# A change to a kernel

A Trainium2 kernel in raw Bass. Each change is traced through the code before it is run; then its result is given, and at the end why.

## The inputs

From the reference program:

~~~python
D_MODEL = 1024
BATCH = 1
SEQ = 256
DEPTH = 4
DEC_BATCH = 8
DEC_SEQ = 8
PAST_LEN = 2048
PAGE_SIZE = 128
N_MIXERS = 3
LAYER_MIXER = tuple(i % N_MIXERS for i in range(DEPTH))
N_RWKV = LAYER_MIXER.count(0)
N_MLA = LAYER_MIXER.count(1)
N_GDN = LAYER_MIXER.count(2)
N_VRES = max(N_RWKV - 1, 0)
NORM_EPS = 1e-6
RW_N = 64
RW_H = D_MODEL // RW_N
RW_DECAY_LORA = 64
RW_A_LORA = 64
RW_V_LORA = 32
RW_G_LORA = 160
RW_LNX_EPS = 64e-5
MLA_H = 16
MLA_NOPE = 64
MLA_ROPE = 32
MLA_V = 64
MLA_Q_LORA = 512
MLA_KV_LORA = 256
MLA_SCALE = (MLA_NOPE + MLA_ROPE) ** -0.5
ROPE_THETA = 10000.0
Q_BLOCK = 128
GDN_QK_H = 8
GDN_V_H = 16
GDN_DK = 128
GDN_DV = 128
GDN_QK_DIM = GDN_QK_H * GDN_DK
GDN_V_DIM = GDN_V_H * GDN_DV
GDN_CONV_DIM = 2 * GDN_QK_DIM + GDN_V_DIM
GDN_IN = GDN_CONV_DIM + GDN_V_DIM + 2 * GDN_V_H
GDN_CONV = 4
GDN_CHUNK = 64
D_FF = 2816
FFN_CONV = 3
kernel_name = 'hybrid_rwkv7_mla_gdn_convffn_step'
~~~

## The kernel

This version passes the check below. Parts that the changes do not touch are left out, as marked.

~~~python
from contextlib import ExitStack
import numpy as np
import concourse.bass as bass
from concourse import mybir
F32 = mybir.dt.float32
I32 = mybir.dt.int32
ALU = mybir.AluOpType
ACT = mybir.ActivationFunctionType
AX = mybir.AxisListType
P = 128
D, SEQ, DEC, STEPS = 1024, 256, 8, 8
DEPTH, DFF = 4, 2816
NT = SEQ + DEC * STEPS
MT = D // P
FT = DFF // P
BLK = MT * NT
DOWN_ROWS = [(0, 8), (8, 8), (16, 6)]
NS = 4
SLOT = 2048
# ... lines 20 to 73 left out
        at, out, off = {}, [], 0
# ... lines 75 to 84 left out
PARAM_ROWS = [("norm_w", 128), ("rw_mu", 96), ("rw_w0", 16), ("rw_a0", 16), ("rw_kk", 16), ("rw_ka", 16),
# ... lines 86 to 92 left out
SHARED = {
    "products": "out_done half_done rkv_done lora1_done lora2_done up_done min_done q_done kn_done v_done ql_done qrs_done "
                "swapped gin_done vs_done",
    "turned": "pro_turned late_turned tail_turned shift_turned y_turned gtail_turned tok_turned ukt_done ctok_done",
# ... lines 97 to 106 left out
    "norm_rstd": "rstd_ln rstd",
    "squares": "sq kk_sq y_sq mla_sq l2_sq",
    "rows_copied": "tail_rows shift_rows gtail_rows y_rows",
    "products_copied": "rkv lora_copied lora2_out q_raw kn ukt ctok vtok ql qrs z_out vs",
# ... lines 111 to 122 left out
    "prologue": "pro_copied eps params2",
    "late_states": "late_copied",
    "rwkv_mix": "shift_kept dx_run dx",
# ... lines 126 to 162 left out
    def to(self, name, step, n=1):
        sem = SEMAPHORE_OF.get(name, name)
        self.count[sem] = self.count.get(sem, 0) + n
        self.found[name, step] = self.count[sem]
        return self.sem(sem), n
    def at(self, name, step):
        return self.sem(SEMAPHORE_OF.get(name, name)), (self.values[name, step] if self.values else 1)
def build(nc, io, values, layers=DEPTH):
    ctx = ExitStack()
    with ctx:
        sig = Signals(nc, ctx, values)
        to, at = sig.to, sig.at
# ... lines 175 to 184 left out
        shift_state = sb("shift_state", [P, P])
        X = sb("x", [P, MT, NT])
        H = sb("h", [P, MT, NT])
        W = sb("weights", [P, NS, SLOT])
        SQ = sb("squares", [P, 4, NT])
        RS = sb("rstd", [P, 2, NT])
        PS = sb("post_scaled", [P, 2, NT])
        SMALL = sb("small", [P, 1936])
        PG = sb("pages", [1, DEC * PAGES], I32)
        AR = (nc.sbuf_usable_end - nc.sbuf_base) // 4 - 32
        A = sb("arena", [P, AR])
# ... lines 196 to 198 left out
        def par(name, i):
            return PT[:, PARAM_AT[name] + i:PARAM_AT[name] + i + 1]
        def block(i):
            return A[:, i * BLK:(i + 1) * BLK].rearrange("p (m t) -> p m t", m=MT)
        def flat(i):
            return A[:, i * BLK:(i + 1) * BLK]
        def arena(off, *dims):
            n = int(np.prod(dims))
            assert off + n <= AR, (off, n, AR)
            ap = A[:, off:off + n]
            if len(dims) == 2:
                ap = ap.rearrange("p (a b) -> p a b", a=dims[0])
            if len(dims) == 3:
                ap = ap.rearrange("p (a b c) -> p a b c", a=dims[0], b=dims[1])
            if len(dims) == 4:
                ap = ap.rearrange("p (a b c d) -> p a b c d", a=dims[0], b=dims[1], c=dims[2])
            return ap
# ... lines 216 to 219 left out
        def slot_view(i, k, n):
            return W[:, i % NS, 0:k * n].rearrange("p (k n) -> p k n", k=k)
# ... lines 222 to 225 left out
        def add_rows(key, parts, p0=0):
            i = len(plan)
            loads, off = [], 0
            for src in parts:
                r, n = src.shape
                loads.append((W[p0:p0 + r, i % NS, off:off + n], src))
                off += n
            plan.append((key, loads))
        for l in range(layers):
            if l in rw_of:
                ri = rw_of[l]
# ... lines 237 to 255 stand in the diff
            elif l == 1:
                for c in range(3):
                    add_weight(("min", c), io["mla_w_in"][0], 8, c * 256, c * 256 + 256)
                src = io["mla_w_in"][0][:, 768:800].rearrange("(k p) n -> p k n", p=P)
                plan.append((("min", 3), [(slot_view(len(plan), 8, P)[:, :, 32 * j:32 * j + 32], src) for j in range(4)]))
                for c in range(4):
# ... lines 262 to 282 left out
            for c in range(4):
                for part, (k0, k) in enumerate(DOWN_ROWS):
                    add_weight(("down", l, c, part), io["ffn_w_down"][l], k, c * 256, c * 256 + 256, k0=k0)
        where = {key: i for i, (key, _) in enumerate(plan)}
        weight_used = {}
        banks = {"n": 0, "ring": list(range(8)), "free": [[] for _ in range(8)], "of": {}}
        def bank(pe, key, *read_by, which=None):
            b = banks["ring"][banks["n"] % len(banks["ring"])] if which is None else which
            banks["n"] += which is None
            for step in banks["free"][b]:
                pe.wait_ge(*at(*step))
            banks["free"][b] = read_by
            banks["of"][key] = b
            return psum[b][:, :]
        def of(key):
            return psum[banks["of"][key]][:, :]
        def mm(pe, out, lhsT, rhs, first, last):
            return pe.matmul(out, lhsT, rhs, start=first, stop=last, skip_group_check=True)
# ... lines 301 to 305 left out
        def pe_first_tiles(pe, q, banks_of, lhsT, done):
# ... lines 307 to 309 left out
            outs = [bank(pe, *b) for b in banks_of]
            for k in range(MT):
                pe.wait_ge(*at("h_raw", (q, k)))
                for i, ps in enumerate(outs):
                    ins = mm(pe, ps[:, 0:NT], lhsT(i, k), H[:, k, :], k == 0, k == 7)
# ... lines 315 to 320 left out
        def dve_scale_h(dve, q, last):
            dve.wait_ge(*at("rstd", q))
            for m in range(MT):
                dve.wait_ge(*at(*(("h_raw_used", (q, m)) if m < 7 else last)))
                dve.tensor_tensor(H[:, m, :], H[:, m, :], RS[:, 1, :], ALU.mult).then_inc(*to("h", (q, m)))
        def x_step(q, m):
            return ("x", (-1, 3 + m // 4 * 3 - 1)) if q == 0 else ("x", (q - 1, m))
        def pe_norm(pe, q):
            ps = bank(pe, ("norm", q), ("rstd_ln", q))
            if q % 2 or q in DEFERRED:
                pe.wait_ge(*at("added", (q, 6)))
                mm(pe, ps[:, 0:NT], ones, RS[:, 0, :], True, False)
# ... lines 333 to 338 left out
        def pool_squares(pool, q):
            pool.wait_ge(*at("sq", (q, 0)))
            for m in range(1, 7):
# ... lines 342 to 344 left out
                pool.tensor_tensor(RS[:, 0, :], SQ[:, 0, :] if m == 1 else RS[:, 0, :], SQ[:, m % 4, :], ALU.add)\
# ... lines 346 to 355 left out
        def act_rstd(act, q, scale):
            act.wait_ge(*at("sq_summed", (q, 7)))
            act.activation(RS[:, 0, :], of(("norm", q))[:, 0:NT], ACT.Ln, bias=EB[:, 0:1], scale=scale)\
               .then_inc(*to("rstd_ln", q))
            act.wait_ge(*at("rstd_ln", q))
            act.activation(RS[:, 1, :], RS[:, 0, :], ACT.Exp, scale=-0.5).then_inc(*to("rstd", q))
        def act_pre_norm(act, q):
            for m in range(MT):
                act.wait_ge(*at(*x_step(q, m)))
                if q in DEFERRED:
                    act.activation(H[:, m, :], X[:, m, :], ACT.Copy, scale=par("norm_w", q * 8 + m))\
                       .then_inc(*to("h_raw", (q, m)))
                    act_square(act, m, X[:, m, :], ("sq", (q, m)),
                               lambda n: ("added", (q, max(n, 1))) if n < 7 else ("sq_summed", (q, 7)))
                else:
                    act_square(act, m, X[:, m, :], ("sq", (q, m)), lambda n: ("sq_summed", (q, n)))
# ... lines 372 to 374 left out
        def dve_pre_norm(dve, q):
            dve.wait_ge(*at("rstd", q))
            for m in range(MT):
                dve.scalar_tensor_tensor(out=H[:, m, :], in0=X[:, m, :], scalar=par("norm_w", q * 8 + m),
                                         in1=RS[:, 1, :], op0=ALU.mult, op1=ALU.mult).then_inc(*to("h", (q, m)))
        def act_outputs(act, q, stored=None):
            for m in range(MT):
# ... lines 382 to 384 left out
                act.activation(H[:, m, :], of(("out", q, m))[:, 0:NT], ACT.Copy).then_inc(*to("out", (q, m)))
# ... lines 386 to 388 left out
        def dve_post_norm(dve, q, out=None):
            dve.wait_ge(*at("rstd", q))
            for m in range(MT):
                dve.wait_ge(*at(*(out(m) if out else ("out", (q, m)))))
                dve.scalar_tensor_tensor(out=PS[:, m % 2, :], in0=H[:, m, :], scalar=par("norm_w", q * 8 + m),
                                         in1=RS[:, 1, :], op0=ALU.mult, op1=ALU.mult).then_inc(*to("post", (q, m)))
                dve.wait_ge(*at("post", (q, m)))
                dve.tensor_tensor(X[:, m, :], X[:, m, :], PS[:, m % 2, :], ALU.add).then_inc(*to("x", (q, m)))
        def weight(pe, key):
            i = where[key]
            pe.wait_ge(*at(f"slot{i % NS}", key))
            return i % NS
        def pe_out_as_ready(pe, q, keys, ready, rhs):
            ws = [W[:, weight(pe, key), :] for key in keys]
            outs = [bank(pe, ("out", q, m), ("out", (q, m))) for m in range(2 * len(keys))]
            for n in range(MT):
                pe.wait_ge(*at(*ready(n)))
                for m, ps in enumerate(outs):
# ... lines 407 to 409 left out
            for c, key in enumerate(keys):
                weight_used[key] = ("out_done", (q, 2 * c + 1))
        def pe_out(pe, q, keys, k, ready, rhs, c0=0):
            for c, slot_keys in enumerate(keys, c0):
                two = len(slot_keys) == 1 and k == 8
                for j in range(2 if two else 1):
# ... lines 416 to 418 left out
                    for key in slot_keys:
                        w = W[:, weight(pe, key), :]
                        for kt in range(k):
# ... lines 422 to 428 left out
                            if kt == k - 1 and key != slot_keys[-1]:
                                ins.then_inc(*to("half_done", (q, m)))
                                weight_used[key] = ("half_done", (q, m))
                    ins.then_inc(*to("out_done", (q, m)))
                    weight_used[slot_keys[-1]] = ("out_done", (q, m))
# ... lines 434 to 442 left out
        HN = NT // 2
# ... lines 444 to 484 left out
        def mixes(eng, names, dst, b1, b2, key):
# ... lines 486 to 488 left out
            eng.tensor_tensor(t1, b12, b11, ALU.subtract).then_inc(*to(mix1, key))
            eng.tensor_tensor(t3, b12, b22, ALU.subtract).then_inc(*to(mix3, key))
            eng.wait_ge(*at(mix1, key))
            eng.tensor_tensor(t2, b22, t1, ALU.subtract).then_inc(*to(mix2, key))
            eng.wait_ge(*at(mix2, key))
            eng.tensor_tensor(t4, b21, t2, ALU.subtract).then_inc(*to(mix4, key))
        PRODUCTS = ("m1", "m6", "m5", "m7", "m2", "m3", "m4")
        def operands(key, b1, b2, mix):
            (a11, a12, a21, a22), (s1, s2, s3, s4) = quarters(key)
            first, last = slice(0, HN), slice(HN, NT)
# ... lines 499 to 503 left out
        UP_MIX = {"m6": "mix2", "m5": "mix1", "m7": "mix3", "m4": "mix4"}
        DOWN_MIX = {"m6": "pmix2", "m5": "pmix1", "m7": "pmix3", "m4": "pmix4"}
# ... lines 506 to 553 left out
        def pe_fast_down(pe, l, c):
# ... lines 555 to 557 left out
            def ready(part, step):
                if c:
                    return []
                first = [("hff", (l, sum(DOWN_ROWS[part]) - 1))] if step == "m1" else []
# ... lines 562 to 574 left out
        def dve_fast_out(dve, pair, before):
# ... lines 576 to 581 left out
            dve.tensor_tensor(U2, fa[:, HN:NT], S1C[c % 2], ALU.subtract).then_inc(*to("u2", pair))
# ... lines 583 to 587 left out
            dve.tensor_tensor(H[:, 2 * c + 1, HN:NT], fb[:, 0:HN], VV, ALU.add).then_inc(*to("c22", pair))
            dve.wait_ge(*at("m3", pair))
            dve.tensor_tensor(H[:, 2 * c, 0:HN], fc[:, 0:HN], S1C[c % 2], ALU.add).then_inc(*to("c11d", pair))
            dve.wait_ge(*at("tt", pair))
            dve.tensor_tensor(H[:, 2 * c, HN:NT], fc[:, HN:NT], TT, ALU.subtract).then_inc(*to("c12", pair))
            dve.wait_ge(*at("m4", pair))
            dve.tensor_tensor(H[:, 2 * c + 1, 0:HN], fd[:, 0:HN], VV, ALU.add).then_inc(*to("c21", pair))
# ... lines 595 to 657 left out
        def pe_tails(pe, l):
            for g, (first, n) in enumerate([(0, 4), (4, 3)]):
                ps = bank(pe, ("tail", l, g), ("tail_rows", (l, g)))
                for i in range(first, first + n):
# ... lines 662 to 664 left out
                    ins = pe.transpose(ps[0:b - a, (i - first) * P:(i - first + 1) * P], TAIL[:, a:b], ident)
                ins.then_inc(*to("tail_turned", (l, g)))
        def act_ffn(act, l):
# ... lines 668 to 675 left out
            def states(s):
                for n in (2 * s, 2 * s + 1):
# ... lines 678 to 680 left out
                    st = ffn_state[:, :].rearrange("p (b j m) -> p b j m", b=DEC, j=2)[:, :, :, half * FT + m]
                    act.activation(sample_window(n % 4)[:, :, 0:2], st, ACT.Copy).then_inc(*to("xp_state", (l, half, m)))
            def first_taps(s):
                for n in (2 * s, 2 * s + 1):
# ... lines 685 to 689 left out
                    act.activation(tap_bank(l, n), XP[:, n % 4, 2:338], ACT.Identity,
                                   scale=par("ffn_conv_w", (l * 3 + 2) * 44 + half * FT + m),
                                   bias=par("ffn_conv_b", l * 44 + half * FT + m)).then_inc(*to("tap2", (l, half, m)))
# ... lines 693 to 767 left out
        def pool_ffn(pool, l):
            pool.wait_ge(*at("rstd", 4 * l + 2))
# ... lines 770 to 785 left out
        def dve_ffn(dve, l):
# ... lines 787 to 789 left out
            for n in range(4):
# ... lines 791 to 793 left out
                dve.tensor_tensor(XP[:, n, 2:258], ps[:, 0:SEQ], RS[:, 1, 0:SEQ], ALU.mult)
                dve.tensor_tensor(sample_window(n)[:, :, 2:10], sample(ps[:, SEQ:NT]), sample(RS[:, 1, SEQ:NT]), ALU.mult)\
# ... lines 796 to 798 left out
            mixes(dve, DVE_MIX, UMIX, H[:, 0:4, :], H[:, 4:8, :], ("up", l))
# ... lines 800 to 812 left out
            def conv(n):
                c, half, j, m = order[n]
                w = lambda tap: par("ffn_conv_w", (l * 3 + tap) * 44 + half * FT + m)
# ... lines 816 to 832 left out
            for s in range(1, len(UP) + 1):
# ... lines 834 to 836 left out
                if key:
# ... lines 838 to 842 left out
                    dve.tensor_tensor(U2, fb[:, 0:HN], S1C[s % 2], ALU.subtract).then_inc(*to("u2", key))
# ... lines 844 to 855 left out
                if key:
                    dve.wait_ge(*at("m3", key))
                    last_half(2 * s, "c12", key, fb[:, 2 * HN:3 * HN], TT, ALU.subtract)
                    dve.wait_ge(*at("m4", key))
                    dve.tensor_tensor(XP[:, (2 * s + 1) % 4, 2:2 + HN], fd[:, 0:HN], U2, ALU.add).then_inc(*to("c21", key))
            for c in range(4):
# ... lines 862 to 869 stand in the diff
        late = [(what, g[i:i + 4]) for what, g in zip(("par", "gdn", "ffn"), late) for i in range(0, len(g), 4)]
        def param_segments():
            row = 0
            for name, n in PARAM_ROWS:
                done = 0
# ... lines 875 to 888 left out
        def act_loads(act):
            act.dma_start(C[:, 0:2 * P], io["const"][:, 0:2 * P]).then_inc(*to("const_in", 0, 16))
            for name, first, r, tile, p0 in param_segments():
                if tile < EARLY:
                    act.dma_start(stage_par[p0:p0 + r, tile, :], stored_rows(name)[first:first + r, :])\
                       .then_inc(*to("param_in", 0, 16))
            act.dma_start(stage_shift, stored_rows("state_rwkv_shift")).then_inc(*to("param_in", 0, 16))
            act.dma_start(C[:, 2 * P:NCONST], io["const"][:, 2 * P:NCONST]).then_inc(*to("const_rest", 0, 16))
        def act_late_loads(act):
            for name, first, r, tile, p0 in param_segments():
                if tile >= EARLY:
                    act.dma_start(stage_par[p0:p0 + r, tile, :], stored_rows(name)[first:first + r, :])\
# ... lines 901 to 905 left out
        def pe_prologue(pe):
# ... lines 907 to 916 left out
            ps = bank(pe, ("pro", 6), ("pro_copied", 6))
            pe.wait_ge(*at("param_in", 0))
            for i in range(EARLY):
                pe.transpose(ps[:, i * P:i * P + P], stage_par[:, i, :], ident)
            pe.transpose(ps[:, EARLY * P:EARLY * P + P], stage_shift, ident).then_inc(*to("pro_turned", 6))
        def dve_prologue(dve):
            dve.memset(EB[:, 0:1], EPS)
            dve.memset(EB[:, 1:2], LNX_EPS).then_inc(*to("eps", 0))
            for g in range(6):
# ... lines 926 to 928 left out
                dve.tensor_copy(X[:, 4 * half:4 * half + 4, t * P:t * P + n],
# ... lines 930 to 933 left out
            dve.tensor_copy(shift_state[:, :], ps[:, EARLY * P:EARLY * P + P]).then_inc(*to("pro_copied", 6))
            dve.wait_ge(*at("pro_copied", 6))
# ... lines 936 to 942 left out
        def late_tile(kind, i):
            if kind == "par":
                r = NPARAM - 9 * P if i == 9 else P
                return stage_par[0:r, i, :], r
            return stage_state[:, i, :], P
        def pe_late_states(pe):
            pe.wait_ge(*at("late_in", 0))
            for g, (what, tiles) in enumerate(late):
                ps = bank(pe, ("late", g), ("late_copied", g))
                for n, tile in enumerate(tiles):
# ... lines 953 to 955 left out
        def act_late_states(act):
            for g, (what, tiles) in enumerate(late):
                act.wait_ge(*at("late_turned", g))
                first, n = tiles[0][1], len(tiles)
                if what == "par":
                    dst = PT[:, first * P:min(first * P + n * P, NPARAM)]
                elif what == "gdn":
                    dst = gdn_state[:, (first - 22) * P:(first - 22 + n) * P]
                else:
                    dst = stage_state[:, first:first + n, :].rearrange("p i r -> p (i r)")
# ... lines 966 to 972 left out
        def pe_final(pe):
            q = 4 * layers - 1
            for g in range(6):
# ... lines 976 to 978 left out
                for i in range(4):
# ... lines 980 to 982 left out
                    ins = pe.transpose(ps[0:n, i * P:(i + 1) * P], X[:, m, t * P:t * P + n], ident)
# ... lines 984 to 996 left out
        BA, BB, BK, BV, BR, BG, BBON, B7, B8, B9, B10 = range(11)
# ... lines 998 to 1001 left out
        SHR = SMALL[0:72, 1808:1936]
        u0 = 7 * BLK
        U = 2304
        h_flat = H[:, :, :].rearrange("p m t -> p (m t)")
# ... lines 1006 to 1013 left out
        RHS = halves[0][:, 256:512].rearrange("p (u n) -> p u n", u=4)
        SAB = halves[1][:, 0:256].rearrange("p (u n) -> p u n", u=4)
        MG = halves[1][:, 256:512].rearrange("p (u n) -> p u n", u=4)
        def heads(ap3):
            return ap3[0:64, :, 0:64], ap3[64:128, :, 64:128]
# ... lines 1019 to 1036 stand in the diff
                pe.wait_ge(*at("mixed", (l, 3, k)))
                ins = mm(pe, psw[0:64, 0:NT], w1[:, k * 64:k * 64 + 64], XM[3][:, k, :], k == 0, k == 7)
                if k == 7:
                    ins.then_inc(*to("lora1_done", (l, "w")))
                pe.wait_ge(*at("mixed", (l, 4, k)))
                ins = mm(pe, psa[64:P, 0:NT], a1[:, k * 64:k * 64 + 64], XM[4][:, k, :], k == 0, k == 7)
            ins.then_inc(*to("lora1_done", (l, "a")))
            for name in "wa":
                weight_used[(name + "1", l)] = ("lora1_done", (l, name))
            w = W[:, weight(pe, ("g1", l)), :]
            for part, n in enumerate((P, 32)):
                ps = bank(pe, ("lora1", l, "g", part), ("lora_copied", (l, "g")))
                for k in range(MT):
                    if part == 0:
                        pe.wait_ge(*at("mixed", (l, 5, k)))
                    ins = mm(pe, ps[0:n, 0:NT], w[:, k * 160 + part * P:k * 160 + part * P + n], XM[5][:, k, :], k == 0, k == 7)
            ins.then_inc(*to("lora1_done", (l, "g")))
            weight_used[("g1", l)] = ("lora1_done", (l, "g"))
            def lora2_wa():
                w2, a2 = (W[:, weight(pe, (name + "2", l)), :] for name in "wa")
# ... lines 1057 to 1063 left out
                for name in "wa":
                    weight_used[(name + "2", l)] = ("lora2_done", (l, name, MT - 1))
            def lora2(name):
                w = W[:, weight(pe, (name + "2", l)), :]
# ... lines 1068 to 1076 left out
                weight_used[(name + "2", l)] = ("lora2_done", (l, name, m))
            def project(i, columns):
                for c in columns:
                    key = ("rkv", l, i, c)
                    w = W[:, weight(pe, key), :]
                    for j in range(2):
                        m = 2 * c + j
                        ps = bank(pe, ("rkv", l, i, m), ("rkv", (l, i, m)))
                        for k in range(MT):
                            if c == 0 and j == 0:
                                pe.wait_ge(*at("mixed", (l, i, k)))
                            ins = mm(pe, ps[:, 0:NT], w[:, k * 256 + j * P:k * 256 + j * P + P], XM[i][:, k, :],
                                     k == 0, k == 7)
# ... lines 1090 to 1097 stand in the diff
                w = W[:, weight(pe, ("v1", l)), :]
                ps = bank(pe, ("lora1", l, "v", 0), ("lora_copied", (l, "v")))
                for k in range(MT):
# ... lines 1101 to 1114 stand in the diff
                pe.wait_ge(*at("kk_sq", (l, m)))
                mm(pe, ps[:, 0:NT], onesB, SQ[:, m % 4, :], True, True).then_inc(*to("kk_summed", (l, m)))
            project(0, range(1, 3))
            bonus(0)
            bonus(1)
            project(0, range(3, 4))
# ... lines 1121 to 1130 left out
                mm(pe, ps[:, 0:NT], onesB, SQ[:, m % 4, :], True, True).then_inc(*to("yvar", (l, m)))
            pe_out_as_ready(pe, q + 1, [("wo", l, c) for c in range(2)], lambda n: ("y_gated", (l, n)), lambda n: block(BA)[:, n, :])
            pe_out(pe, q + 1, [[("wo", l, c)] for c in range(2, 4)], 8, lambda n: [], lambda n: block(BA)[:, n, :], 2)
            pe_norm(pe, q + 1)
        def act_rwkv(act, l):
            ri, q = rw_expect(l)
# ... lines 1137 to 1149 stand in the diff
                for m in tiles:
                    act.wait_ge(*at("rkv_done", (l, i, m)))
                    act.activation(block(projections[i])[:, m, :], of(("rkv", l, i, m))[:, 0:NT], ACT.Copy)\
                       .then_inc(*to("rkv", (l, i, m)))
            def lora2_out(*names):
                for m, name in ((m, name) for m in range(MT) for name in names):
                    act.wait_ge(*at("lora2_done", (l, name, m)))
                    src = of(("lora2", l, name, m))[:, 0:NT]
                    if name == "g":
                        ins = act.activation(block(BG)[:, m, :], src, ACT.Copy)
                    else:
                        dst, bias = {"w": (BR, NW0 + ri * 8), "a": (BB, NA0 + ri * 8), "v": (BBON, NV0)}[name]
# ... lines 1162 to 1167 stand in the diff
                    ins = act.activation(mids["a"], of(("lora1", l, "a", 0))[64:P, 0:NT], ACT.Copy)
                elif name == "w":
                    ins = act.activation(mids["w"], of(("lora1", l, "w", 0))[0:64, 0:NT], ACT.Exp, scale=scale)
                else:
                    act.activation(MID[:, 3, :], of(("lora1", l, "g", 0))[:, 0:NT], ACT.Exp, scale=scale)
# ... lines 1173 to 1195 stand in the diff
            copy_out(1, range(5, 8))
            for m in range(4):
                act.wait_ge(*at("kkr", (l, m)))
                act_square(act, m, block(BA)[:, m, :], ("kk_sq", (l, m)), lambda n: ("kk_summed", (l, n)))
            act.activation(flat(B8), flat(B7), ACT.Exp, scale=-1.0).then_inc(*to("decay_inv", l))
            if l == 0:
                act.wait_ge(*at("ffn_state_t", 0))
            copy_out(0, range(2))
            for m in range(4, MT):
                act.wait_ge(*at("kkr", (l, m)))
                act_square(act, m, block(BA)[:, m, :], ("kk_sq", (l, m)), lambda n: ("kk_summed", (l, n)))
# ... lines 1207 to 1210 left out
            act.activation(flat(B7), flat(B7), ACT.Exp).then_inc(*to("decay", l))
            copy_out(0, range(2, 8))
# ... lines 1213 to 1221 left out
            act_outputs(act, q + 1, ("shift_stored", l))
        def kk_rstd(act, l, m):
# ... lines 1224 to 1226 left out
            act.activation(block(BBON)[:, m, :], of(("kkss", l, m))[:, 0:NT], ACT.Ln, bias=EB[:, 0:1])\
               .then_inc(*to("kk_ln", (l, m)))
            act.wait_ge(*at("kk_ln", (l, m)))
            act.activation(block(BBON)[:, m, :], block(BBON)[:, m, :], ACT.Exp, scale=-0.5)\
               .then_inc(*to("kk_rstd", (l, m)))
        def y_rstd(act, l, m):
            act.wait_ge(*at("yvar", (l, m)))
            act.activation(block(B7)[:, m, :], of(("yvar", l, m))[:, 0:NT], ACT.Ln, bias=EB[:, 1:2], scale=1.0 / 64)\
               .then_inc(*to("y_ln", (l, m)))
            act.wait_ge(*at("y_ln", (l, m)))
            act.activation(block(B7)[:, m, :], block(B7)[:, m, :], ACT.Exp, scale=-0.5)\
# ... lines 1238 to 1257 stand in the diff
                    if last is not None:
                        dve.wait_ge(*(at("rkv_done", (l, last, 7)) if last < 3 else at("lora1_done", (l, "rkvwag"[last]))))
# ... lines 1260 to 1268 stand in the diff
                    dve.tensor_scalar(v, v, 1.0, None, ALU.add).then_inc(*to("mid_sum", (l, name)))
                dve.wait_ge(*at("mid_sum", (l, name)))
                for v in views:
                    ins = dve.reciprocal(v, v)
                if name == "w":
                    ins.then_inc(*to("mid_recip", l))
# ... lines 1275 to 1277 left out
            def sigmoid(b, name, step):
                dve.wait_ge(*at("lora2_out", (l, name, 7)))
                dve.tensor_scalar(flat(b), flat(b), 1.0, None, ALU.add).then_inc(*to("sig_sum", (l, name)))
                dve.wait_ge(*at("sig_sum", (l, name)))
                dve.reciprocal(flat(b), flat(b)).then_inc(*to(step, l))
                dve.wait_ge(*at(step, l))
# ... lines 1284 to 1292 stand in the diff
            mix(0)
            dve.wait_ge(*at("log_decay", l))
            dve.wait_ge(*at("mixed", (l, 0, 7)))
            for m in range(MT):
                ins = dve.tensor_tensor_scan(block(B7)[:, m, :], const("seg64"), block(BR)[:, m, :], 0.0, ALU.mult, ALU.add)
            ins.then_inc(*to("log_sum", l))
            dve.wait_ge(*at("log_sum", l))
            dve.tensor_copy(GE[:, :, 4:12], block(B7)[:, :, SEQ + 7::8]).then_inc(*to("log_end", l))
            dve.tensor_tensor(flat(BR), flat(B7), flat(BR), ALU.subtract).then_inc(*to("log_prev", l))
            dve.wait_ge(*at("log_end", l))
            dve.wait_ge(*at("log_prev", l))
            for b in (B7, BR):
                part = block(b)[:, :, SEQ:NT].rearrange("p m (b s) -> p m b s", b=DEC)
                ins = dve.tensor_tensor(part, part, GE[:, :, 4:12].unsqueeze(3).broadcast_to([P, MT, DEC, 8]), ALU.subtract)
            ins.then_inc(*to("log_ref", l))
            for m in range(MT):
                ins = dve.tensor_scalar(H[:, m, :], block(BB)[:, m, :], par("rw_ka", ri * 8 + m),
                                        PX[:, OMKA + ri * 8 + m:OMKA + ri * 8 + m + 1], ALU.mult, ALU.add)
            ins.then_inc(*to("k_gain", l))
            if ri:
                sigmoid(BBON, "v", "v_sig")
                dve.wait_ge(*at("v_first_in", 0))
                dve.tensor_tensor(flat(BA), flat(BA), flat(BV), ALU.subtract).then_inc(*to("v_diff", l))
                dve.wait_ge(*at("v_diff", l))
                dve.tensor_tensor(flat(BA), flat(BA), flat(BBON), ALU.mult).then_inc(*to("v_part", l))
                dve.wait_ge(*at("v_part", l))
                dve.tensor_tensor(flat(BV), flat(BV), flat(BA), ALU.add).then_inc(*to("v_mixed", l))
                dve.wait_ge(*at("v_mixed", l))
            for m in range(MT):
                dve.wait_ge(*at("rkv", (l, 1, m)))
                dve.tensor_scalar(block(BA)[:, m, :], block(BK)[:, m, :], par("rw_kk", ri * 8 + m), None, ALU.mult)\
# ... lines 1324 to 1326 left out
            h_rows = H[:, :, :].rearrange("p m t -> p (m t)")
            dve.tensor_tensor(flat(BK), flat(BK), h_rows, ALU.mult).then_inc(*to("k_mod", l))
            def bonus_in(m):
                dve.wait_ge(*at("rkv", (l, 0, m)))
                dve.scalar_tensor_tensor(out=H[:, m, :], in0=block(B10)[:, m, :],
                                         scalar=par("rw_rk", ri * 8 + m), in1=block(BK)[:, m, :],
                                         op0=ALU.mult, op1=ALU.mult).then_inc(*to("rk", (l, m)))
            def decayed(m):
                dve.wait_ge(*at("rk", (l, m)))
                dve.tensor_tensor(block(BK)[:, m, :], block(BK)[:, m, :], block(B8)[:, m, :], ALU.mult)
                dve.tensor_tensor(block(BR)[:, m, :], block(B10)[:, m, :], block(B7)[:, m, :], ALU.mult)\
                   .then_inc(*to("prepared", (l, m)))
            def bonus_out(m):
                dve.wait_ge(*at("bonus_summed", (l, m)))
                dve.tensor_tensor(block(BBON)[:, m, :], of(("bonus", l, m))[:, 0:NT], block(BV)[:, m, :], ALU.mult)\
# ... lines 1342 to 1346 left out
            dve.tensor_tensor(flat(BA), flat(BA), flat(BBON), ALU.mult).then_inc(*to("kk", l))
            dve.wait_ge(*at("kk", l))
            dve.tensor_tensor(flat(BB), flat(BA), flat(BB), ALU.mult).then_inc(*to("b", l))
            dve.wait_ge(*at("b", l))
            dve.wait_ge(*at("decay_prev", l))
            dve.scalar_tensor_tensor(out=flat(BA), in0=flat(BA), scalar=-1.0, in1=flat(BR), op0=ALU.mult,
                                     op1=ALU.mult).then_inc(*to("a_decayed", l))
            dve.wait_ge(*at("decay_inv", l))
            dve.tensor_tensor(flat(BB), flat(BB), flat(B8), ALU.mult)
            dve.wait_ge(*at("decay", l))
            dve.tensor_copy(GE[:, :, 0:4], block(B7)[:, :, 63:SEQ:64]).then_inc(*to("a_scaled", l))
# ... lines 1358 to 1373 left out
            for m in range(MT):
                dve.wait_ge(*at("y_rstd", (l, m)))
                t = block(B8)[:, m, :]
                dve.tensor_tensor(t, block(BR)[:, m, :], block(B7)[:, m, :], ALU.mult).then_inc(*to("y1", (l, m)))
                dve.wait_ge(*at("y1", (l, m)))
                dve.tensor_scalar(t, t, par("rw_lnx_w", ri * 8 + m), par("rw_lnx_b", ri * 8 + m), ALU.mult, ALU.add)\
                   .then_inc(*to("y2", (l, m)))
                dve.wait_ge(*at("y2", (l, m)))
                dve.tensor_tensor(t, t, block(BBON)[:, m, :], ALU.add).then_inc(*to("y3", (l, m)))
                dve.wait_ge(*at("y3", (l, m)))
                dve.tensor_tensor(block(BA)[:, m, :], t, block(BG)[:, m, :], ALU.mult).then_inc(*to("y_gated", (l, m)))
# ... lines 1385 to 1404 left out
        def ea_r(tile, t0):
            return A[:, BA * BLK:BA * BLK + 2 * BR * BLK].rearrange("p (x n) -> p x n", x=2)[:, :, tile * NT + t0:tile * NT + t0 + 64]
# ... lines 1407 to 1439 left out
        SIN = [by.rearrange("p (g n) -> p g n", g=4) for by in
               [SMALL[:, 96 + 512 * i:608 + 512 * i] for i in range(3)] + [h_flat[:, 2048:2560]]
               + [arena(BB * BLK + 4096 + 512 * i, 512) for i in range(4)]]
        M0 = [arena(BB * BLK + 512 * i, 512) for i in range(4)]
        VM = [arena(BB * BLK + 2048 + 512 * i, DEC, 64) for i in range(2)]
        SAM = [arena(BB * BLK + 3072 + 512 * i, DEC, 64) for i in range(2)]
# ... lines 1446 to 1460 left out
        def pool_rwkv_chunks(pool, l):
# ... lines 1462 to 1467 left out
            def sample_ends(s):
                by_half(EA[s], block(BA)[:, 4 * s:4 * s + 4, SEQ:NT])
# ... lines 1470 to 1483 left out
        def sp_rwkv_states(sp, l):
            ri = rw_of[l]
            quarters = [(c, side) for c in range(2) for side in range(2)]
            def rows(ap, j, c, side):
                return ap[ri][c::2, 2 * j + side].rearrange("g v k -> v g k")
# ... lines 1489 to 1500 left out
            if ri == 0:
                sp.wait_ge(*at("v_first_stored", 0))
# ... lines 1503 to 1601 left out
        def pe_rwkv_chunks(pe, l):
# ... lines 1603 to 1606 left out
            for g in range(5):
                for lev in levels(2 * g):
                    first, second = group_steps(g, lev)
# ... lines 1610 to 1708 left out
        def act_prompt_state(act, l, j):
            ri, u = rw_of[l], j % 2
# ... lines 1711 to 1717 left out
        def act_rwkv_chunks(act, l):
# ... lines 1719 to 1723 left out
            for g in range(5):
                for lev in levels(2 * g):
                    first, second = group_steps(g, lev)
# ... lines 1727 to 1761 left out
        def dve_level(dve, l, n, lev):
# ... lines 1763 to 1772 left out
            first = 64 if lev == levels(n)[-1] else 0
# ... lines 1774 to 1799 left out
        def dve_rwkv_chunks(dve, l):
# ... lines 1801 to 1803 left out
            for g in range(5):
                for lev in levels(2 * g):
                    first, second = group_steps(g, lev)
# ... lines 1807 to 1937 left out
        def pe_gdn(pe, l):
# ... lines 1939 to 1993 left out
            for g in range(5):
                for lev in levels(2 * g):
                    first, second = group_steps(g, lev)
# ... lines 1997 to 2016 left out
            def ready(part, step):
                first = [("g_gated", (s, 4 * part + 3)) for s in range(2)] if step == "m1" else []
                mix = UP_MIX if part else DOWN_MIX
# ... lines 2020 to 2055 left out
        def pe_gdn_step(pe, l, n, k):
# ... lines 2057 to 2074 left out
            elif part == 2:
                outs = [bank(pe, ("go", n, c, x), ("go", (n, c, x))) for x in range(2)]
# ... lines 2077 to 2084 left out
                for x, hs in enumerate(sides):
                    mm(pe, outs[x][:, 0:64], GV[hs, u, :], un["aq"][hs, c, :], not c, True).then_inc(*to("go_done", (n, c, x)))
# ... lines 2087 to 2153 left out
        def act_gdn(act, l):
# ... lines 2155 to 2227 left out
            for g in range(5):
                for lev in levels(2 * g):
                    first, second = group_steps(g, lev)
# ... lines 2231 to 2353 left out
        def dve_gdn(dve, l):
# ... lines 2355 to 2439 left out
            for g in range(5):
                for lev in levels(2 * g):
                    first, second = group_steps(g, lev)
# ... lines 2443 to 2565 left out
        def pool_gdn(pool, l):
            pool.wait_ge(*at("rstd", gq))
            pool.memset(MID, 0.0).then_inc(*to("g_zero", 0))
            pool.memset(XG[:, :, 0:3], 0.0)
            for t in range(32):
                if t >= 4:
                    pool.wait_ge(*at("gconv", t - 4))
                st = gdn_state[:, :].rearrange("p (b j m) -> p b j m", b=DEC, j=3)[:, :, :, t]
                pool.tensor_copy(g_window(t % 4)[:, :, 0:3], st).then_inc(*to("gxp_state", t))
# ... lines 2575 to 2690 left out
        def sp_pages(sp, b):
            if b == 0:
                sp.wait_ge(*at("rstd", mq))
# ... lines 2694 to 3051 left out
        def dve_mla(dve, l):
            def raw(m):
                x = CQ[:, m, :] if m < 4 else LT[:, m - 4, :] if m < 6 else KR
                dve.wait_ge(*at("min_done", m))
                dve.tensor_tensor(x, of(("min", m))[:, 0:NT], RS[:, 1, :], ALU.mult).then_inc(*to("min_raw", m))
# ... lines 3057 to 3059 left out
            dve.wait_ge(*at("rstd", mq))
# ... lines 3061 to 3082 left out
            for i in range(MH + 4):
                if i < MH:
# ... lines 3085 to 3094 left out
                    dve.tensor_reduce(MMAX[:, s, 1:2], ps[:, P:384], AX.X, ALU.max).then_inc(*to("p_maxr", h))
# ... lines 3096 to 3110 left out
            for kind, n in mla_order():
# ... lines 3112 to 3121 left out
                elif kind == "score":
# ... lines 3123 to 3126 left out
                    dve.tensor_reduce(SMX[:, g:g + 1], of(("score", b, g)), AX.X, ALU.max).then_inc(*to("s_gmax", (b, g)))
                elif kind == "new":
# ... lines 3129 to 3133 left out
                    dve.tensor_reduce(SMX[:, 4:5], ps, AX.X, ALU.max).then_inc(*to("s_gmax", (b, 4)))
                elif kind == "weigh":
# ... lines 3136 to 3139 left out
                    dve.tensor_reduce(SNM[:, 0:1], SMX, AX.X, ALU.max).then_inc(*to("s_maxr", b))
                    dve.wait_ge(*at("s_maxr", b))
                    dve.tensor_scalar(SNM[:, 1:2], SNM[:, 0:1], -SCALE, None, ALU.mult).then_inc(*to("s_max", b))
                elif kind == "values":
# ... lines 3144 to 3153 left out
                    dve.tensor_reduce(SRC[:, 0:1], SSM, AX.X, ALU.add).then_inc(*to("s_sum", b))
# ... lines 3155 to 3162 left out
        def pool_mla(pool, l):
            pool.wait_ge(*at("rstd", mq))
# ... lines 3165 to 3188 left out
        def _(sp):
            sp_prologue(sp)
            for i, (key, loads) in enumerate(plan):
                if i >= NS:
                    sp.wait_ge(*at(*weight_used[plan[i - NS][0]]))
# ... lines 3194 to 3246 left out
def declare(nc, arrays):
    io = {name: nc.dram_tensor(name, a.shape, mybir.dt.from_np(a.dtype), kind="ExternalInput").ap()
          for name, a in arrays.items()}
    for name, shape in OUTPUTS:
        io[name] = nc.dram_tensor("out_" + name, shape, F32, kind="ExternalOutput").ap()
    io["ffn_state_t"] = nc.dram_tensor("ffn_state_t", (P, DEPTH * 704), F32, kind="Internal").ap()
    io["v_first"] = nc.dram_tensor("v_first", (P, BLK), F32, kind="Internal").ap()
# ... lines 3254 to 3266 left out
~~~

## The check

Each version is built for the chip and then run in the instruction-level simulator with its race detector on. The run must end, and the outputs must be finite and agree with the reference within bounds. A version can fail by a data race, a semaphore race, a deadlock, NaN or inf, wrong values, a read of memory that it has not written, or a refusal by the build. The simulator fills memory that was never written with NaN and refuses most reads of bytes that still belong to an earlier tile.

## Change 1, to the kernel above

~~~diff
--- before.py
+++ after.py
@@ -237,19 +237,20 @@
                 def add_projection(i, columns):
                     for c in columns:
                         add_weight(("rkv", l, i, c), io["rw_wrkv"][ri, i], 8, c * 256, c * 256 + 256)
+                add_projection(2, range(4))
                 add_weight(("w1", l), io["rw_w1"][ri], 8, 0, 64)
                 add_weight(("a1", l), io["rw_a1"][ri], 8, 0, 64)
                 add_weight(("g1", l), io["rw_g1"][ri], 8, 0, 160)
                 add_rows(("w2", l), [io["rw_w2"][ri]])
                 add_rows(("a2", l), [io["rw_a2"][ri]], 64)
+                add_projection(1, range(1))
                 add_rows(("g2", l), [io["rw_g2"][ri, 0:P], io["rw_g2"][ri, P:160]])
-                add_projection(2, range(4))
                 if ri:
                     add_weight(("v1", l), io["rw_v1"][0], 8, 0, 32)
-                add_projection(1, range(1))
+                add_projection(1, range(1, 2))
                 if ri:
                     add_rows(("v2", l), [io["rw_v2"][0]])
-                add_projection(1, range(1, 4))
+                add_projection(1, range(2, 4))
                 add_projection(0, range(4))
                 for c in range(4):
                     add_weight(("wo", l, c), io["rw_wo"][ri], 8, c * 256, c * 256 + 256)
@@ -862,8 +863,8 @@
                 dve_fast_out(dve, ("down", l, c), ("down", l, c - 1) if c else slot_key(l, FASTS[-1]))
             dve_post_norm(dve, q + 1, lambda m: ("c21" if m % 2 else "c12", ("down", l, m // 2)))
         stage_x = arena(0, 3, D)
-        stage_par = arena(2 * BLK, 10, P)
-        stage_shift = arena(2 * BLK + 10 * P, P)
+        stage_par = arena(10 * BLK + 28 * P, 10, P)
+        stage_shift = arena(10 * BLK + 38 * P, P)
         stage_state = arena(10 * BLK, 28, P)
         EARLY = 3
         late = [("par", i) for i in range(EARLY, 10)], [("state", 22 + i) for i in range(6)], [("state", i) for i in range(22)]
@@ -1019,18 +1020,36 @@
         def rw_expect(l):
             return rw_of[l], 4 * l
         projections = [B10, BK, BV]
-        mix_order = [3, 4, 5, 2, 1, 0]
-        mix_slot = {3: B8, 4: B9, 5: BBON, 2: B9, 1: B8, 0: B9}
-        slot_before = {2: 4, 1: 3, 0: 2}
+        mix_order = [2, 3, 4, 5, 1, 0]
+        mix_slot = {2: B9, 3: B8, 4: BA, 5: BBON, 1: B8, 0: B9}
+        slot_before = {1: 3, 0: 2}
         def pe_rwkv(pe, l):
             ri, q = rw_expect(l)
             pe_norm(pe, q)
             if l == 0:
                 pe.wait_ge(*at("const_rest", 0))
+            XM = {i: block(mix_slot[i]) for i in mix_order}
+            first = [W[:, weight(pe, ("rkv", l, 2, c)), :] for c in range(3)]
+            outs = [bank(pe, ("rkv", l, 2, m), ("rkv", (l, 2, m))) for m in range(6)]
+            for k in range(MT):
+                pe.wait_ge(*at("mixed", (l, 2, k)))
+                for m, ps in enumerate(outs):
+                    ins = mm(pe, ps[:, 0:NT], first[m // 2][:, k * 256 + m % 2 * P:k * 256 + m % 2 * P + P], XM[2][:, k, :],
+                             k == 0, k == 7)
+                    if k == 7:
+                        ins.then_inc(*to("rkv_done", (l, 2, m)))
+            for c in range(3):
+                weight_used[("rkv", l, 2, c)] = ("rkv_done", (l, 2, 2 * c + 1))
+            w = W[:, weight(pe, ("rkv", l, 2, 3)), :]
+            for m in (6, 7):
+                ps = bank(pe, ("rkv", l, 2, m), ("rkv", (l, 2, m)))
+                for k in range(MT):
+                    ins = mm(pe, ps[:, 0:NT], w[:, k * 256 + m % 2 * P:k * 256 + m % 2 * P + P], XM[2][:, k, :], k == 0, k == 7)
+                ins.then_inc(*to("rkv_done", (l, 2, m)))
+            weight_used[("rkv", l, 2, 3)] = ("rkv_done", (l, 2, 7))
             ps = bank(pe, ("shift", l), ("shift_rows", l))
             pe.wait_ge(*at("shift_kept", l))
             pe.transpose(ps[0:72, 0:P], SHO, ident).then_inc(*to("shift_turned", l))
-            XM = {i: block(mix_slot[i]) for i in mix_order}
             w1, a1 = (W[:, weight(pe, (name + "1", l)), :] for name in "wa")
             psw, psa = (bank(pe, ("lora1", l, name, 0), ("lora_copied", (l, name))) for name in "wa")
             for k in range(MT):
@@ -1090,8 +1109,8 @@
                         ins.then_inc(*to("rkv_done", (l, i, m)))
                     weight_used[key] = ("rkv_done", (l, i, m))
             lora2_wa()
+            project(1, range(1))
             lora2("g")
-            project(2, range(4))
             if l == 0:
                 pe_late_states(pe)
             if ri:
@@ -1101,14 +1120,14 @@
                     ins = mm(pe, ps[0:32, 0:NT], w[:, k * 32:k * 32 + 32], XM[2][:, k, :], k == 0, k == 7)
                 ins.then_inc(*to("lora1_done", (l, "v")))
                 weight_used[("v1", l)] = ("lora1_done", (l, "v"))
-            project(1, range(1))
+            project(1, range(1, 2))
             if ri:
                 lora2("v")
             def bonus(m):
                 ps = bank(pe, ("bonus", l, m), ("bonus_v", (l, m)))
                 pe.wait_ge(*at("rk", (l, m)))
                 mm(pe, ps[:, 0:NT], onesB, H[:, m, :], True, True).then_inc(*to("bonus_summed", (l, m)))
-            project(1, range(1, 4))
+            project(1, range(2, 4))
             project(0, range(1))
             for m in range(MT):
                 ps = bank(pe, ("kkss", l, m), ("kk_ln", (l, m)))
@@ -1137,13 +1156,6 @@
             act_pre_norm(act, q)
             if l == 0:
                 act_late_loads(act)
-            act.wait_ge(*at("shift_turned", l))
-            act.activation(SHR, of(("shift", l))[0:72, 0:P], ACT.Copy).then_inc(*to("shift_rows", l))
-            act.wait_ge(*at("shift_rows", l))
-            act.dma_start(io["p_rwkv_shift"][ri].rearrange("o (m p) -> (o m) p", p=P), SHR[0:8, :])\
-               .then_inc(*to("shift_stored", l, 16))
-            act.dma_start(io["s_rwkv_shift"][ri].rearrange("b (m p) -> (b m) p", p=P), SHR[8:72, :])\
-               .then_inc(*to("shift_stored", l, 16))
             if ri == 0:
                 act.wait_ge(*at("params2", 0))
             def copy_out(i, tiles):
@@ -1162,6 +1174,17 @@
                         ins = act.activation(block(dst)[:, m, :], src, ACT.Exp, scale=-1.0,
                                              bias=PX[:, bias + m:bias + m + 1])
                     ins.then_inc(*to("lora2_out", (l, name, m)))
+            copy_out(2, range(8))
+            if ri == 0:
+                act.wait_ge(*at("rkv", (l, 2, 7)))
+                act.dma_start(io["v_first"], flat(BV)).then_inc(*to("v_first_stored", 0, 16))
+            act.wait_ge(*at("shift_turned", l))
+            act.activation(SHR, of(("shift", l))[0:72, 0:P], ACT.Copy).then_inc(*to("shift_rows", l))
+            act.wait_ge(*at("shift_rows", l))
+            act.dma_start(io["p_rwkv_shift"][ri].rearrange("o (m p) -> (o m) p", p=P), SHR[0:8, :])\
+               .then_inc(*to("shift_stored", l, 16))
+            act.dma_start(io["s_rwkv_shift"][ri].rearrange("b (m p) -> (b m) p", p=P), SHR[8:72, :])\
+               .then_inc(*to("shift_stored", l, 16))
             for name, scale in (("w", -2.0), ("a", None), ("g", -1.0)):
                 act.wait_ge(*at("lora1_done", (l, name)))
                 if name == "a":
@@ -1173,23 +1196,20 @@
                     ins = act.activation(MID[0:32, 4, :], of(("lora1", l, "g", 1))[0:32, 0:NT], ACT.Exp, scale=scale)
                 ins.then_inc(*to("lora_copied", (l, name)))
             lora2_out("w", "a")
+            copy_out(1, range(2))
             lora2_out("g")
-            copy_out(2, range(8))
             if l == 0:
                 act_late_states(act)
-            if ri == 0:
-                act.wait_ge(*at("rkv", (l, 2, 7)))
-                act.dma_start(io["v_first"], flat(BV)).then_inc(*to("v_first_stored", 0, 16))
-            else:
+            if ri:
                 act.wait_ge(*at("v_first_stored", 0))
                 act.dma_start(flat(BA), io["v_first"]).then_inc(*to("v_first_in", 0, 16))
                 act.wait_ge(*at("lora1_done", (l, "v")))
                 act.activation(mids["v"], of(("lora1", l, "v", 0))[0:32, 0:NT], ACT.Copy)\
                    .then_inc(*to("lora_copied", (l, "v")))
-            copy_out(1, range(2))
+            copy_out(1, range(2, 4))
             if ri:
                 lora2_out("v")
-            copy_out(1, range(2, 5))
+            copy_out(1, range(4, 5))
             act.wait_ge(*at("log_ref", l))
             act.activation(flat(BR), flat(BR), ACT.Exp).then_inc(*to("decay_prev", l))
             act.activation(GE[:, :, 4:12], GE[:, :, 4:12], ACT.Exp).then_inc(*to("decay_end", l))
@@ -1238,20 +1258,32 @@
                .then_inc(*to("y_rstd", (l, m)))
         def dve_rwkv(dve, l):
             ri, q = rw_expect(l)
-            dve_pre_norm(dve, q)
-            dve.wait_ge(*at("h", (q, 7)))
+            dx = block(B7)
+            st = shift_state[:, ri * 64:(ri + 1) * 64].rearrange("p (b m) -> p m b", m=MT)
+            def normed(k):
+                dve.scalar_tensor_tensor(out=H[:, k, :], in0=X[:, k, :], scalar=par("norm_w", q * 8 + k),
+                                         in1=RS[:, 1, :], op0=ALU.mult, op1=ALU.mult).then_inc(*to("h", (q, k)))
+            def mixed(i, k):
+                dve.scalar_tensor_tensor(out=block(mix_slot[i])[:, k, :], in0=dx[:, k, :],
+                                         scalar=par("rw_mu", (ri * 6 + i) * 8 + k), in1=H[:, k, :],
+                                         op0=ALU.mult, op1=ALU.add).then_inc(*to("mixed", (l, i, k)))
+            if l == 0:
+                dve.wait_ge(*at("pro_copied", 6))
+            dve.wait_ge(*at("rstd", q))
+            normed(0)
+            for k in range(MT):
+                dve.wait_ge(*at("h", (q, k)))
+                dve.tensor_tensor(dx[:, k, 1:NT], H[:, k, 0:NT - 1], H[:, k, 1:NT], ALU.subtract).then_inc(*to("dx_run", (l, k)))
+                if k + 1 < MT:
+                    normed(k + 1)
+                dve.wait_ge(*at("dx_run", (l, k)))
+                dve.tensor_scalar(dx[:, k, 0:1], H[:, k, 0:1], -1.0, None, ALU.mult)
+                dve.tensor_tensor(dx[:, k, SEQ::8], st[:, k, :], H[:, k, SEQ::8], ALU.subtract).then_inc(*to("dx", (l, k)))
+                dve.wait_ge(*at("dx", (l, k)))
+                mixed(2, k)
             sho = SHO.rearrange("p (b m) -> p m b", m=MT)
             dve.tensor_copy(sho[:, :, 0:1], H[:, :, 255:256])
             dve.tensor_copy(sho[:, :, 1:9], H[:, :, SEQ + 7::8]).then_inc(*to("shift_kept", l))
-            dx = block(B7)
-            dve.tensor_tensor(dx[:, :, 1:NT], H[:, :, 0:NT - 1], H[:, :, 1:NT], ALU.subtract).then_inc(*to("dx_run", l))
-            dve.wait_ge(*at("dx_run", l))
-            dve.tensor_scalar(dx[:, :, 0:1], H[:, :, 0:1], -1.0, None, ALU.mult)
-            st = shift_state[:, ri * 64:(ri + 1) * 64].rearrange("p (b m) -> p m b", m=MT)
-            if l == 0:
-                dve.wait_ge(*at("pro_copied", 6))
-            dve.tensor_tensor(dx[:, :, SEQ::8], st, H[:, :, SEQ::8], ALU.subtract).then_inc(*to("dx", l))
-            dve.wait_ge(*at("dx", l))
             def mix(*inputs):
                 for i in inputs:
                     last = slot_before[i] if i in slot_before else None
@@ -1260,9 +1292,7 @@
                     if last == 2 and ri:
                         dve.wait_ge(*at("lora1_done", (l, "v")))
                 for k, i in ((k, i) for k in range(MT) for i in inputs):
-                    dve.scalar_tensor_tensor(out=block(mix_slot[i])[:, k, :], in0=dx[:, k, :],
-                                             scalar=par("rw_mu", (ri * 6 + i) * 8 + k), in1=H[:, k, :],
-                                             op0=ALU.mult, op1=ALU.add).then_inc(*to("mixed", (l, i, k)))
+                    mixed(i, k)
             def mid(name, views):
                 dve.wait_ge(*at("lora_copied", (l, name)))
                 for v in views:
@@ -1284,9 +1314,8 @@
             mix(3, 4)
             mix(5)
             mid("w", [mids["w"]])
-            mix(2)
+            mix(1)
             mid("g", [MID[:, 3, :], MID[0:32, 4, :]])
-            mix(1)
             sigmoid(BR, "w", "w_sig")
             dve.tensor_scalar(flat(BR), flat(BR), -float(np.exp(-0.5)), None, ALU.mult).then_inc(*to("log_decay", l))
             sigmoid(BB, "a", "a_sig")
~~~

### Trace

1. Hunks in order.
 - Weight plan: the four `("rkv", l, 2, c)` loads come first. `("rkv", l, 1, 0)` goes between `a2` and `g2`, and c=1 goes between `v1` and `v2`.
 - Staging: `stage_par` and `stage_shift` leave block 2 for `10 * BLK + 28 * P` and `10 * BLK + 38 * P`.
 - Slots: mix 4 moves from B9 to BA, and mix order becomes 2, 3, 4, 5, 1, 0.
 - PE: the value projection opens the layer with six banks at once, then m=6 and 7. Project 1 is split around `lora2("g")` and `v1`.
 - ACT: `copy_out(2)` and the `v_first` store go before the shift rows, and `copy_out(1, ...)` is re-split.
 - DVE: norm, `dx` and mix 2 are fused per tile k, with `shift_kept` after them. `mix(2)` goes, and `mix(1)` precedes `mid("g")`.

2. Weight ring. Plan positions from the layer's start: rkv2 c0..c3 at 0..3, w1 4, a1 5, g1 6, w2 7, a2 8, rkv1 c0 9, g2 10, then (ri) v1 11, rkv1 c1 12, v2 13, rkv1 c2, c3 14, 15, then rkv0. PE takes `first` (0..2), c3, w1/a1, g1, `lora2_wa` (7, 8), `project(1, range(1))` (9), `lora2("g")` (10), v1, `project(1, range(1, 2))`, `lora2("v")`, `project(1, range(2, 4))`. This is the same order. Could a slot reload wait on a later user? Index 4 waits for rkv2 c0, index 9 for a1, index 10 for g1, index 13 for rkv1 c0, all consumed earlier by PE. Each `weight_used` for c<3 names `("rkv_done", (l, 2, 2 * c + 1))`, which is the last matmul reading that slot, at k=7. No cycle and no early overwrite.

3. PSUM banks. With norm at s, m=0..5 take s+1..s+6, m=6 s+7, m=7 s+8 (norm's bank, freed by `rstd_ln`). Shift takes s+9 and waits `rkv (l,2,0)`; psw s+10, psa s+11 and g s+12, s+13 wait `rkv` 1..4. Does ACT produce those before needing anything that PE does afterwards? ACT's first PE wait after the norm is `copy_out(2, range(8))`, on `rkv_done` 0..7; `shift_turned` comes only after it. PE issues m=6 and 7 without waiting on a copy of m=0. The initial ring is `list(range(8))`, so six open groups sit in six different banks, and `first_mm` clears bits only in its own bank. Lines that may alter the ring in later layers are left out.
 `lora2_wa` banks from s+14 wait `rkv` 5, 6, 7, `shift_rows`, `lora_copied` w, a, g, g, all of which ACT issues before `lora2_out("w", "a")`. Closed.

4. Rest of the three-way order. After `lora2_wa`, PE does project 1 c0, and ACT does `lora2_out("w","a")` then `copy_out(1, range(2))`: same order. Then g on both; then late states on both; then v1 against `lora_copied (l,"v")`; then m=2, 3 against `copy_out(1, range(2, 4))`; then v; then m=4 and up. DVE: `mix(3, 4)`, `mix(5)`, `mid("w")`, `mix(1)`. Does `mix(1)` wait for something behind it? `slot_before[1]` is 3, so it waits `lora1_done (l,"w")`, which needs only mix 3 tiles. `mid("g")` follows and waits on `lora_copied (l,"g")`, needing mix 5, already issued. PE's project 1 c0 needs mix 1, which is before `sigmoid(BR, "w", ...)`. `mix(0)` waits `rkv_done (l,2,7)` and, for ri=1, `lora1_done (l,"v")`; PE reaches that after `lora2("g")`, whose `mid("g")` DVE has already done. ACT stalls on `log_ref` after tile m=4, as DVE needs `lora2_out` w and a and mix 0, none of which needs that stall to end. No deadlock.

5. Slots against readers.
 - B9 holds mix 2 from the start until `mix(0)`; readers are the rkv2 matmuls and v1, both waited. PE reads `XM[2]` in v1 having already met `mixed (l,2,k)`.
 - B8 goes from mix 3 to mix 1, guarded by `lora1_done w`; ACT's `decay_inv` write comes after `rkv_done (l,1,7)` through `copy_out(1, range(5, 8))`.
 - BA is new. In layer 0, BA (0..2559) overlaps `stage_x` (0..3071). Mix 4 is written after `rstd`, which follows squares of X, which follow the copied transposes of `stage_x`; the reads have ended.
 - In layer 3, ACT's `dma_start(flat(BA), io["v_first"])` could overwrite mix 4 under PE. ACT waits `lora1_done (l,"a")` in its loop before that, and PE's increment is on the last `a` matmul, k=7. For ri=0, DVE's `kkr` write follows `lora2_out a`, hence the same matmul.

6. Fused DVE loop. Trip k=0: wait `rstd`, `normed(0)`, wait `h (q,0)`, `dx_run (l,0)` over columns 1..319, `normed(1)` on another tile, wait `dx_run`, column 0, then columns 256, 264, ..., 312 (8 elements, `st[:, 0, :]` also 8), wait `dx`, `mixed(2, 0)`. Trip 4 is the same with tile 5 normed ahead; trip 7 norms nothing. Is the column-0 write seen by `mixed`? It carries no increment, but `dx` is on a later DVE instruction. The Trainium skill's TensorE page gives strict FIFO for the VectorE queue, and its VectorE page warns that a read right behind a write is stale without a semaphore or an intervening op; here both an op and the wait on that op stand between. The overwrite of columns 256.. follows the `dx_run` wait. `shift_kept` follows `h (q,7)`. `pro_copied` is waited in front, so `shift_state` is ready. `h`, `dx_run`, `dx` and `shift_kept` are all raised by DVE alone, so shared counts climb in trace order.
 Operands are SBUF at full partitions with [P,1] scalars, hence one start quadrant.

7. `v_first` store. ACT waits its own `rkv (l,2,7)`, so BV has landed before the DMA reads it. Nothing printed rewrites BV in layer 0 before SP's `v_first_stored` wait. The DMA now precedes the two shift stores. Does its semaphore sit in a group with `shift_stored`? Those `SHARED` lines are left out.

8. Staging. BK is 5120..7679, where `stage_par` stood, and `copy_out(1, range(2))` now writes BK before the late transposes. With the move, `stage_par` is 25600 + 3584 = 29184..30463 and `stage_shift` 30464..30591. `stage_state` ends at 29183, so there is no overlap, and B10 ends at 28159. `copy_out(0)` into B10 still waits `ffn_state_t`. PE reads the late tiles after `late_in`.
 Space: 30592 fp32 must be at most `AR`. Printed tensors take 71232 bytes, the arena 122368, of about 212992; some 19 KB remain for PT, C, PX and states whose sizes are partly left out. The total cannot be formed. Chunk buffers that might be prepared early above 29184 are also left out.

9. Weighing. No printed line yields a race, a cycle or stale data. The riskiest new access is mix 4 in BA against the `v_first` reload, closed by `act.wait_ge(*at("lora1_done", (l, name)))` for "a"; next is BK's early write, closed by moving the staging. What remains is arena size and unseen users of its tail. The forecast is a pass.

Verdict before the run: it passes the check (chance of passing: 82 in 100).

### Result

The version passed the check.

## Why change 1 passed

A near version failed with a data race:

~~~text
RaceCondition: Single-core race (core 0)
WRITE(arena) without proper synchronization with prior op WRITE(arena) that updates late_in to 16, but this WRITE only waited on late_in >= 0. The prior op is SDMA packets on HWDGE queue of Activation (qActDynamicHW) engines 0,1,2,3,4 (#17 on engine 0).
Prior Instruction I-20005 : ACT DMACopy out=[dt.float32@arena_set+5504:[[30942, 95], [1, 128]]] in=[dt.float32@gdn_conv_w_set+4224:[[128, 95], [1, 128]]] queue=qActDynamicHW mode=Copy oob_is_err=True cce_op=AluOpType.bypass single_packet=False ant_dge_precooked=True  update:S[late_in]+=16
[cut]
~~~

From that version to this one:

~~~diff
--- before.py
+++ after.py
@@ -864,6 +864,6 @@
             dve_post_norm(dve, q + 1, lambda m: ("c21" if m % 2 else "c12", ("down", l, m // 2)))
         stage_x = arena(0, 3, D)
-        stage_par = arena(2 * BLK, 10, P)
-        stage_shift = arena(2 * BLK + 10 * P, P)
+        stage_par = arena(10 * BLK + 28 * P, 10, P)
+        stage_shift = arena(10 * BLK + 38 * P, P)
         stage_state = arena(10 * BLK, 28, P)
         EARLY = 3
~~~

The easiest place to break is key block BK, floats 5120 to 7679 of each arena row. `copy_out(1, range(2))` now stands before `act_late_states(act)`, and on PE `project(1, range(1))` stands before `pe_late_states(pe)`. The copies therefore no longer follow `pe.wait_ge(*at("late_in", 0))`. Previously the first key copies came after the late states, whose `late_turned` wait implied that the late loads had landed.

The near version kept `stage_par = arena(2 * BLK, 10, P)`. Its message names a load into `arena_set+5504`, which is 5120 + 3 * 128: parameter tile 3, the first with `tile >= EARLY`. The later write waited only on `late_in >= 0`. The message cuts off that write; it is likely the ACT copy of key tile m=1, floats 5440 to 5759.

This version uses `arena(10 * BLK + 28 * P, 10, P)`, floats 29184 to 30463, with `stage_shift` to 30591. That lies past `stage_state`, which ends at 29183, and past B10, which ends at 28159. The printed row pitch 30942 shows that it fits, with 350 floats spare. The deciding rule comes from the message: a write must be ordered after an earlier DMA write of the same bytes. The chip was not run.

The trace in hindsight. The forecast was right. Step 8 decided it: "`copy_out(1, range(2))` now writes BK before the late transposes", with the moved staging as the remedy; the near message bears this out.

Step 8 is false in "Printed tensors take 71232 bytes": `shift_state`, [P, P], is also printed and adds 512, giving 71744 even without `pages`. Its conclusion stands.

Step 4 is false in "which needs only mix 3 tiles": PE is in order, and its loop waits for `mixed (l, 4, k)` at k=0 to 6 before the k=7 matmul that raises `lora1_done (l, "w")`. DVE issues `mix(3, 4)` before `mix(1)`, so that conclusion stands too.

The result settles its two open doubts, arena size and users of the tail, as far as the simulator checks; the pitch 30942 confirms the size. Step 7's doubt about semaphore grouping rested on left-out `SHARED` lines, and step 3's about the later ring on left-out lines; the pass settles both only for the simulator.

To carry over. When a block's first write moves ahead of the wait that retires staged DMA loads, compare the block's address range with every staging range still in flight, and check that relocated staging fits the arena.
